# A change to a kernel

A Trainium2 kernel in Tile. Each change is traced through the code before it is run; then its result is given, and at the end why.

## The inputs

From the reference program:

~~~python
D_MODEL = 1024
BATCH = 1
SEQ = 1024
DEPTH = 1
D_MIX = D_MODEL
D_RWKV = D_MIX // 2
D_CONV = D_MIX - D_RWKV
HEAD_DIM = 64
N_RWKV_HEADS = D_RWKV // HEAD_DIM
N_CONV_GROUPS = D_CONV // HEAD_DIM
W_LORA = 32
A_LORA = 32
V_LORA = 32
G_LORA = 96
CONV_WIDTH = 31
FFN_CONV_WIDTH = 3
D_FF = 2816
GLU_COLS = 2 * D_CONV
RWKV_COLS = 3 * D_RWKV + W_LORA + A_LORA + G_LORA
COLS_FIRST = GLU_COLS + RWKV_COLS
COLS_REST = COLS_FIRST + V_LORA
RMS_EPS = 1e-6
LN_EPS = 1e-5
GN_EPS = 64e-5
kernel_name = "rwkv7_conformer_hymba_convffn_trunk"
_drawn_inputs = setup_inputs
def setup_inputs(seed: int = 0) -> dict:
    key = jax.random.key(seed)
    ks = iter(jax.random.split(key, 40))
    f32 = jnp.float32
    def nrm(shape, scale):
        return jax.random.normal(next(ks), shape, f32) * scale
    def unif(shape, lo, hi):
        return jax.random.uniform(next(ks), shape, f32, lo, hi)
    L, Lr = DEPTH, DEPTH - 1
    return {
        "x": nrm((BATCH, SEQ, D_MODEL), 1.0),
        "w_in_first": nrm((D_MODEL, COLS_FIRST), D_MODEL ** -0.5),
        "mu_first": unif((RWKV_COLS,), 0.0, 1.0),
        "w_in_rest": nrm((Lr, D_MODEL, COLS_REST), D_MODEL ** -0.5),
        "mu_rest": unif((Lr, RWKV_COLS + V_LORA), 0.0, 1.0),
        "vres_v0": nrm((Lr, D_RWKV), 0.5),
        "vres_up": nrm((Lr, V_LORA, D_RWKV), 0.1),
        "decay_w0": unif((L, D_RWKV), -6.0, 1.0),
        "decay_up": nrm((L, W_LORA, D_RWKV), 0.1),
        "iclr_a0": nrm((L, D_RWKV), 0.5),
        "iclr_up": nrm((L, A_LORA, D_RWKV), 0.1),
        "gate_up": nrm((L, G_LORA, D_RWKV), G_LORA ** -0.5),
        "k_k": 0.85 + nrm((L, D_RWKV), 0.05),
        "k_a": 1.0 + nrm((L, D_RWKV), 0.05),
        "r_k": nrm((L, N_RWKV_HEADS, HEAD_DIM), 0.1),
        "lnx_g": 1.0 + nrm((L, D_RWKV), 0.05),
        "lnx_b": nrm((L, D_RWKV), 0.01),
        "cconv_w": nrm((L, CONV_WIDTH, D_CONV), CONV_WIDTH ** -0.5),
        "cconv_b": nrm((L, D_CONV), 0.01),
        "cln_g": 1.0 + nrm((L, D_CONV), 0.05),
        "cln_b": nrm((L, D_CONV), 0.01),
        "w_out": nrm((L, D_MIX, D_MODEL), D_MIX ** -0.5),
        "norm_pre_mix": 1.0 + nrm((L, D_MODEL), 0.05),
        "norm_post_mix": 1.0 + nrm((L, D_MODEL), 0.05),
        "norm_pre_ffn": 1.0 + nrm((L, D_MODEL), 0.05),
        "norm_post_ffn": 1.0 + nrm((L, D_MODEL), 0.05),
        "ffn_up": nrm((L, D_MODEL, 2 * D_FF), D_MODEL ** -0.5),
        "ffn_conv_w": nrm((L, FFN_CONV_WIDTH, 2 * D_FF), FFN_CONV_WIDTH ** -0.5),
        "ffn_conv_b": nrm((L, 2 * D_FF), 0.01),
        "ffn_down": nrm((L, D_FF, D_MODEL), D_FF ** -0.5),
    }
def setup_inputs(seed=0):
    import zlib
    import numpy as np
    out = dict(_drawn_inputs(seed))
    spreads = {}
    factors = {'decay_up': 3.732, 'lnx_b': 8.0, 'cconv_b': 4.803, 'cln_b': 8.0, 'ffn_conv_b': 7.022}
    for name, (base, spread) in spreads.items():
        noise = np.random.default_rng([zlib.crc32(name.encode()), seed]).standard_normal(out[name].shape)
        drawn = base * np.exp(spread * noise) if base else spread * noise
        out[name] = __import__('jax').numpy.asarray(drawn.astype(out[name].dtype))
    for name, factor in factors.items():
        out[name] = (out[name] * factor).astype(out[name].dtype)
    return out
~~~

## The kernel

This version passes the check below. Parts that the changes do not touch are left out, as marked.

~~~python
import math
from contextlib import ExitStack, contextmanager
from itertools import islice
from types import SimpleNamespace
import numpy as np
import concourse.bacc as bacc
import concourse.bass as bass
import concourse.mybir as mybir
import concourse.tile as tile
from concourse.bass_utils import run_bass_kernel_spmd
F32 = mybir.dt.float32
F32R = mybir.dt.float32r
BF16 = mybir.dt.bfloat16
AF = mybir.ActivationFunctionType
ALU = mybir.AluOpType
AX = mybir.AxisListType
PSUM = bass.MemoryType.PSUM
DRAM = bass.MemoryType.DRAM
P = 128
SEQ = 1024
D = 1024
KT = D // P
HALF = 512
QUARTER = 256
CH = 64
NCH = QUARTER // CH
NH = 8
D_RWKV = 512
D_CONV = 512
W_LORA = 32
A_LORA = 32
G_LORA = 96
CONV_W = 31
D_FF = 2816
FT = D_FF // P
GLU = 2 * D_CONV
RMS_EPS = 1e-6
LN_EPS = 1e-5
GN_EPS = 64e-5
DECAY = math.exp(-0.5)
BUFS = {"v": 2, "gd": 1, "pt": 4, "kk": 1, "l8": 5, "ca": 6, "ck": 5, "r": 2,
        "bvg": 2, "mixr": 1, "co": 5, "po": 2, "c": 4, "t2": 2}
EARLY, EVERY = 8, 3
PRIO = {"first": -1000, "top": 500, "rwkv": 1000, "norm": 200000, "conv": 300000, "proj": 400000}
PARAMS = [
    ("mu_r", 4), ("mu_k", 4), ("mu_v", 4), ("mu_wa", 1), ("mu_g", 1),
    ("k_k", 4), ("k_a", 4), ("r_k", 4), ("lnx_g", 4), ("lnx_b", 4),
    ("w0", 4), ("a0", 4), ("cb", 4), ("cln_g", 4), ("cln_b", 4),
    ("pre_mix", 8), ("pre_ffn", 8), ("cw", 4 * CONV_W),
    ("fw", 3 * 2 * FT), ("fb", 2 * FT),
]
POFF = {}
_o = 0
# ... lines 54 to 56 left out
NPAR = _o
CONSTS = [("ident", 128), ("blk", 128), ("mask", 65), ("scan", 256)]
COFF = {}
# ... lines 60 to 63 left out
NCONST = _o
def constants():
    c = np.zeros((P, NCONST), np.float32)
    def put(name, v):
        c[:, COFF[name][0]:COFF[name][1]] = v
    i = np.arange(P)
    put("ident", np.eye(P))
    put("blk", (i[:, None] // 64) == (i[None, :] // 64))
    put("mask", (i[:, None] % CH) <= np.arange(-1, CH)[None, :])
    put("scan", (np.arange(QUARTER) % CH != 0)[None, :])
    return c
class Trunk:
    def __init__(self, ctx, tc, a):
        self.ctx, self.tc, self.nc, self.a = ctx, tc, tc.nc, a
        self.at = dict(PRIO)
        self.n = 0
    def nm(self, s):
        self.n += 1
        return f"{s}_{self.n}"
    @contextmanager
    def stream(self, name):
        old, self.tc.cur_priority = self.tc.cur_priority, self.at[name]
        yield
        self.at[name], self.tc.cur_priority = self.tc.cur_priority, old
    def bank(self, tag="pb"):
        return self.psum.tile([P, 512], F32, tag=tag, bufs=self.banks[tag], name=self.nm(tag))
    def tl(self, tag, shape, dt=F32):
        return self.mix.tile(shape, dt, tag=tag, bufs=BUFS[tag], name=self.nm(tag))
    def par(self, name, j, n=P):
        c = POFF[name] + j
        return self.params[:n, c:c + 1]
    def con(self, name):
        return self.const[:, COFF[name][0]:COFF[name][1]]
    def mm(self, out, lhsT, rhs, start=True, stop=True, skip=False):
        return self.nc.tensor.matmul(out, lhsT, rhs, start=start, stop=stop, skip_group_check=skip)
    def after(self, i, first):
        self.tc.add_manual_dep(
            i.ins, first.ins.name,
            mybir.DependencyInfo(mybir.DependencyClass.NoSync, mybir.DependencyReason.DATA),
            reason="the bank's first matmul clears it")
    def transpose(self, out, in_, n=P):
        self.nc.tensor.transpose(out, in_, self.con("ident")[:n, :n])
    def rstd(self, out, ssum, scale, eps, tag="var"):
        n = out.shape[1]
        v = self.small.tile([P, 8], F32, tag=tag, bufs=2, name=self.nm("var"))
        self.nc.vector.tensor_scalar(v[:, :n], ssum, scale, eps, ALU.mult, ALU.add)
        self.nc.gpsimd.tensor_tensor(out, v[:, :n], self.mhalf[:, :n], ALU.pow)
    def split(self, hi, lo, src, pool=False):
        eng = self.nc.gpsimd if pool else self.nc.vector
        return self.nc.scalar.copy(hi, src), eng.tensor_tensor(lo, src, hi.bitcast(F32), ALU.subtract)
    def weight(self, src, shape, held=False):
        with self.tc.high_priority():
            raw = self.wp.tile(shape, F32, tag="wr", bufs=3, name=self.nm("wr"))
            self.nc.sync.dma_start(raw, src)
            if held:
                hi, lo = (self.hp.tile(shape, F32R, tag="h", name=self.nm("w")) for _ in range(2))
            else:
                hi, lo = (self.wp.tile(shape, F32R, tag=t, bufs=2, name=self.nm(t)) for t in ("wh", "wl"))
            self.split(hi, lo, raw, True)
        return hi, lo
    def setup(self):
        nc, tc, ctx, a = self.nc, self.tc, self.ctx, self.a
        pool = lambda name, **kw: ctx.enter_context(tc.tile_pool(name=name, bufs=1, **kw))
        self.cp = pool("const")
        self.small = ctx.enter_context(tc.tile_pool(name="small", bufs=4))
        self.wp = ctx.enter_context(tc.tile_pool(name="wp", bufs=1))
        self.hp = ctx.enter_context(tc.tile_pool(name="hp", bufs=2 * KT))
        self.dp = pool("dram", space=DRAM)
        self.rowp = pool("rowp")
        cp = self.cp
        self.params = cp.tile([P, NPAR], F32, name="params")
        self.const = cp.tile([P, NCONST], F32, name="const")
# ... lines 136 to 139 left out
        self.mhalf = cp.tile([P, 8], F32, name="mhalf")
        nc.gpsimd.memset(self.mhalf, -0.5)
        self.mixd = self.dp.tile([SEQ, D], F32, name="mixd")
        self.x1d = self.dp.tile([SEQ, D], F32, name="x1d")
        self.ssq = cp.tile([P, 8, 4], F32, name="ssq")
        self.ecarry = cp.tile([P, 2, EARLY, 2], F32, name="ecarry")
    def setup_mixer(self, ctx):
        nc, tc, a = self.nc, self.tc, self.a
        pool = lambda name, bufs=1: ctx.enter_context(tc.tile_pool(name=name, bufs=bufs))
        cp = pool("mconst")
        self.mix = pool("mix")
        self.psum = ctx.enter_context(tc.tile_pool(name="psum", bufs=1, space=PSUM))
        self.banks = {"pb": 2, "pc": 1, "pe": 2}
        self.xs = [self.psum.tile([P, 512], F32, name=f"xs{g}") for g in range(2)]
        self.wa = cp.tile([P, HALF], F32, name="wa")
        self.dw = cp.tile([P, 16 + 1024], F32, name="dw")
        nc.gpsimd.memset(self.dw[0:64, 528:1040], 0.0)
        self.Y = self.psum.tile([P, 512], F32, name="Y")
        self.lora = cp.tile([P, 2, D_RWKV], F32, name="lora")
        nc.sync.dma_start(self.lora, a["lora"])
        n = POFF["k_k"]
        self.omu = cp.tile([P, n], F32, name="omu")
        nc.vector.tensor_scalar(self.omu, self.params[:, :n], -1.0, 1.0, ALU.mult, ALU.add)
        self.hw0 = cp.tile([P, 8], F32, name="hw0")
        nc.vector.tensor_scalar(self.hw0, self.params[:, POFF["w0"]:POFF["w0"] + 8], 0.5, None, ALU.mult)
        self.ka = cp.tile([P, 8], F32, name="ka")
# ... lines 166 to 170 left out
        self.carry = cp.tile([P, n], F32, name="carry")
        self.ccarry = cp.tile([P, 4, CONV_W - 1], F32, name="ccarry")
    def channels(self, rows, gname, hs, toks, tags=("pn",), diags=None):
        nc = self.nc
        n = len(rows) * P
# ... lines 176 to 192 left out
    def pairs(self, what):
        return [tuple(self.hp.tile([P, HALF], F32R, tag="h", name=self.nm(what)) for _ in range(2))
                for _ in range(KT)]
    def load_rows(self, h, rows):
        for t, row in enumerate(rows):
            rs = slice(h * HALF + t * P, h * HALF + (t + 1) * P)
            for j in range(2):
                self.nc.sync.dma_start(row[j], self.a["x"][rs, j * 512:(j + 1) * 512])
    def norm_rows(self, rows):
        nc = self.nc
        for t, row in enumerate(rows):
            ss = self.small.tile([P, 4], F32, tag="ss", name=self.nm("ss"))
            if t % 2:
                bs = self.small.tile([P, 4, 6], F32, tag="gn", bufs=3, name=self.nm("bs"))[:, 0:2]
# ... lines 207 to 218 left out
    def project(self, src, m, hs):
        ps = self.bank()
        for j in range(2):
            wh, wl = self.weight(src[j], [P, 4, m])
            for kk in range(4):
                hi, lo = hs[4 * j + kk]
                first, last = j == 0 and kk == 0, j == 1 and kk == 3
                self.mm(ps[:m], wh[:, kk], hi, start=first, stop=False)
                self.mm(ps[:m], wh[:, kk], lo, start=False, stop=False)
                self.mm(ps[:m], wl[:, kk], hi, start=False, stop=last)
        return ps
    def shift(self, ps, out, mu, h, n=P):
        nc = self.nc
        m = self.params[:n, mu:mu + 1]
        with self.tc.high_priority():
            nc.scalar.activation(out, ps[:n], AF.Copy, scale=self.omu[:n, mu:mu + 1])
            if h == 1:
                nc.vector.scalar_tensor_tensor(
                    out[:, 0:1], self.carry[:n, mu:mu + 1], m, out[:, 0:1], ALU.mult, ALU.add)
            else:
                nc.vector.tensor_copy(self.carry[:n, mu:mu + 1], ps[:n, HALF - 1:HALF])
            nc.vector.scalar_tensor_tensor(
                out[:, 1:], ps[:n, :HALF - 1], m, out[:, 1:], ALU.mult, ALU.add)
    def wa_in(self, h, hs, st):
        nc = self.nc
        ps = self.project(self.a["w_wa"], 64, hs)
        wa = self.wa[0:64]
        self.shift(ps, wa, POFF["mu_wa"], h, 64)
        nc.scalar.activation(wa[:W_LORA], wa[:W_LORA], AF.Tanh)
        st["wa"] = wa
    def gate_in(self, h, hs, st):
        nc = self.nc
        ps = self.project(self.a["w_g"], G_LORA, hs)
        g = self.tl("gd", [G_LORA, HALF])
        self.shift(ps, g, POFF["mu_g"], h, G_LORA)
        nc.scalar.activation(g, g, AF.Tanh, scale=0.5)
        nc.vector.tensor_scalar(g, g, 0.5, 0.5, ALU.mult, ALU.add)
        st["g"] = g
    def rkv_in(self, h, hs, st, name):
        name, pp = name
        j = "rkv".index(name)
        if name == "v":
            t = self.tl("v", [P, 2, HALF])
        else:
            t = self.row("row", 4).rearrange("p (l t) -> p l t", l=2)
        for l in range(2):
            i = 4 * j + 2 * pp + l
            self.shift(self.project(self.a["w_in"][i], P, hs), t[:, l], POFF["mu_r"] + i, h)
        st[name, pp] = t
    def glu_in(self, h, hs, st, i):
        nc, a = self.nc, self.a
        ps2 = self.project(a["w_in"][16 + i], P, hs)
        c = self.tl("c", [P, CONV_W - 1 + HALF])
        with self.tc.high_priority():
            nc.scalar.activation(c[:, CONV_W - 1:], ps2, AF.Tanh, scale=0.5)
        ps1 = self.project(a["w_in"][12 + i], P, hs)
        if h == 0:
            nc.gpsimd.memset(c[:, :CONV_W - 1], 0.0)
        else:
            nc.gpsimd.tensor_copy(c[:, :CONV_W - 1], self.ccarry[:, i])
        with self.tc.high_priority():
            nc.vector.scalar_tensor_tensor(c[:, CONV_W - 1:], c[:, CONV_W - 1:], 1.0, ps1, ALU.add, ALU.mult)
        if h == 0:
            nc.gpsimd.tensor_copy(self.ccarry[:, i], c[:, HALF:])
        st["c", i] = c
    def conv(self, st, i):
        nc = self.nc
        c, co, acc = st["c", i], self.tl("co", [P, HALF]), self.bank("pc")
        st["co", i] = co
        w = lambda j: self.par("cw", i * CONV_W + j)
        nc.scalar.activation(acc, c[:, :HALF], AF.Identity, scale=w(0), bias=self.par("cb", i))
        for j in range(1, CONV_W):
            out = co if j == CONV_W - 1 else acc
            nc.vector.scalar_tensor_tensor(out, c[:, j:j + HALF], w(j), acc, ALU.mult, ALU.add)
    def conv_norm(self, st):
        nc = self.nc
        co = [st["co", i] for i in range(4)]
        for t in range(4):
            sl = slice(t * P, (t + 1) * P)
            ps = self.bank("pe")
            for i in range(4):
                self.transpose(ps[:, i * P:(i + 1) * P], co[i][:, sl])
            bs = self.small.tile([P, 6], F32, tag="cs", name=self.nm("bs"))
            nc.vector.bn_stats(bs, ps)
            mv = self.small.tile([P, 4], F32, tag="cs", name=self.nm("mv"))
            nc.vector.bn_aggr(mv[:, 0:2], bs)
            self.rstd(mv[:, 2:3], mv[:, 1:2], 1.0, LN_EPS, "cv")
            xn = self.tl("t2", [P, D_CONV])
            nc.vector.tensor_scalar(xn, ps, mv[:, 0:1], mv[:, 2:3], ALU.subtract, ALU.mult)
            ps = self.bank("pe")
            for i in range(4):
                self.transpose(ps[:, i * P:(i + 1) * P], xn[:, i * P:(i + 1) * P])
            for i in range(4):
                nc.scalar.activation(co[i][:, sl], ps[:, i * P:(i + 1) * P], AF.Silu,
                                     bias=self.par("cln_b", i), scale=self.par("cln_g", i))
    def elementwise(self, q, st):
        nc = self.nc
        off = (q % 2) * QUARTER
        tok = slice(off, off + QUARTER)
        w3 = lambda t: t.rearrange("p l (c t) -> p l c t", c=NCH)
        flat = lambda t: t.rearrange("p l t -> p (l t)")
        temp = lambda: self.tl("pt", [P, 2, QUARTER])
        halves = [slice(l * QUARTER, (l + 1) * QUARTER) for l in range(2)]
        w = SimpleNamespace(off=off, st=st, GD=[], bon=[], R=[], CA=[], CK=[], bv=[])
        w.GE = self.small.tile([P, NCH, NH], F32, tag="GE", bufs=2, name=self.nm("GE"))
        w.AR, w.BK = (self.tl("l8", [P, 4, NCH, 2, CH]) for _ in range(2))
        kk4 = self.tl("kk", [P, 4, QUARTER])
        for pp in range(2):
            k, kk = st["k", pp][:, :, tok], kk4[:, 2 * pp:2 * pp + 2]
            ss = self.bank("pe")
            for l in range(2):
                nc.scalar.activation(kk[:, l], k[:, l], AF.Square, scale=self.par("k_k", 2 * pp + l))
            self.mm(ss, self.con("blk"), flat(kk))
            nc.vector.tensor_scalar(flat(kk), ss, 1e-24, None, ALU.max)
        nc.scalar.activation(kk4, kk4, AF.Ln)
        nc.scalar.activation(kk4, kk4, AF.Exp, scale=-0.5)
        for pp in range(2):
            r, k = (st[n, pp][:, :, tok] for n in "rk")
            ar, bk = w.AR[:, 2 * pp:2 * pp + 2], w.BK[:, 2 * pp:2 * pp + 2]
            kk, sg, aa, e = kk4[:, 2 * pp:2 * pp + 2], temp(), temp(), temp()
            wf, av = self.bank("pe"), self.bank("pe")
            for l in range(2):
                p = 2 * pp + l
                cs = slice(p * P, (p + 1) * P)
                so = halves[l]
                self.mm(wf[:, so], self.lora[:W_LORA, 0, cs], st["wa"][:W_LORA, tok])
                self.mm(av[:, so], self.lora[W_LORA:64, 0, cs], st["wa"][W_LORA:, tok])
                nc.scalar.activation(sg[:, l], wf[:, so], AF.Tanh, bias=self.hw0[:, p:p + 1], scale=0.5)
                nc.scalar.activation(aa[:, l], av[:, so], AF.Tanh, bias=self.hw0[:, 4 + p:5 + p], scale=0.5)
            nc.vector.tensor_scalar(flat(sg), flat(sg), 1.0, None, ALU.add)
            for l in range(2):
                nc.vector.tensor_tensor_scan(sg[:, l], self.con("scan"), sg[:, l], 0.0, ALU.mult, ALU.add)
                nc.vector.scalar_tensor_tensor(kk[:, l], k[:, l], self.par("k_k", 2 * pp + l), kk[:, l],
                                               ALU.mult, ALU.mult)
            nc.scalar.activation(e, sg, AF.Exp, scale=-0.5 * DECAY)
# ... lines 354 to 357 left out
            gd = self.small.tile([P, 2 * NCH], F32, tag="gd", bufs=4, name=self.nm("gd"))
# ... lines 359 to 377 left out
    def scores(self, w, j):
        nc = self.nc
        AR, BK = w.AR, w.BK
# ... lines 381 to 384 left out
        for c in (2 * j, 2 * j + 1):
            CA = self.tl("ca", [P, NH, CH])
# ... lines 387 to 397 left out
    def keys(self, w):
# ... lines 399 to 403 left out
        for c in range(NCH):
# ... lines 405 to 407 left out
            CK = self.tl("ck", [P, NH, CH])
            w.CK.append(CK)
            nc.scalar.copy(CK, ps.rearrange("p (h t) -> p h t", h=NH))
        w.RT = RT = self.tl("l8", [P, NCH * NH, CH])
        nc.gpsimd.memset(RT[32:64, :, 0:32], 0.0)
        rv = RT.rearrange("p (c q d) t -> p d q c t", c=NCH, q=4)
        for hd in range(2):
# ... lines 415 to 417 left out
    def bonus(self, w):
        nc = self.nc
        st, off = w.st, w.off
        for j in range(2):
# ... lines 422 to 425 left out
            for pp in range(2):
                nc.vector.tensor_tensor(b[:, 2 * pp:2 * pp + 2],
                                        bo[:, pp * 256:(pp + 1) * 256].rearrange("p (l t) -> p l t", l=2),
                                        st["v", pp][:, :, off + j * P:off + (j + 1) * P], ALU.mult)
            w.bv.append(b)
    def inverses(self, w):
# ... lines 432 to 442 left out
        for j in range(1, 15):
            n = 15 - j
            tmp = self.small.tile([P, 56], F32, tag="sub", bufs=1, name=self.nm("sub"))
# ... lines 446 to 449 left out
    def merge(self, w):
        nc = self.nc
        Lq, RT = w.L, w.RT
        up = self.dw[64:128, 528:1040].rearrange("p (u j) -> p u j", j=16)
        for g in range(2):
            gs = slice(32 * g, 32 * g + 32)
            nc.vector.transpose(up[gs].rearrange("p u j -> p j u"),
                                self.dw[gs, 16:1040].rearrange("p (i j) -> p j i", j=32)[:, 0:16])
            for e in range(2):
                o = 16 * (1 - e)
                c = 32 * g + 16 * e
                w.mark = nc.vector.transpose(
                    RT[gs, :, c:c + 16].rearrange("p u i -> p i u"),
                    self.dw[64 * e + 32 * g:64 * e + 32 * g + 32, o:o + 512].rearrange("p (i j) -> p i j", i=16))
        ps, yp = self.bank("pe"), self.bank("pe")
        U = NCH * NH
        for u in range(U):
            for g in range(2):
                gs = slice(32 * g, 32 * g + 32)
                self.mm(ps[gs, u * 16:(u + 1) * 16], Lq[64 + 32 * g:96 + 32 * g, u, gs], up[gs, u])
        xv = self.dw[0:64, 0:512]
        nc.scalar.copy(xv, ps[0:64])
        for u in range(U):
            for g in range(2):
                gs = slice(32 * g, 32 * g + 32)
                self.mm(yp[32 * g:32 * g + 16, u * 16:(u + 1) * 16], xv[gs, u * 16:(u + 1) * 16],
                        RT[gs, u, 32 * g + 16:32 * g + 32])
        for g in range(2):
            rows = slice(32 * g, 32 * g + 16)
            nc.scalar.copy(RT[rows, :, 32 * g + 16:32 * g + 32], yp[rows].rearrange("p (u j) -> p u j", j=16))
        for b in range(2):
            tp = self.bank("pe")
            us = slice(16 * b, 16 * b + 16)
            for u in range(16):
                self.transpose(tp[0:32, u * 32:(u + 1) * 32], RT[0:32, 16 * b + u, 0:32], 32)
            nc.scalar.copy(Lq[64:96, us, 0:32], tp[0:32].rearrange("p (u j) -> p u j", j=32))
        lv = Lq.rearrange("p (c q d) t -> p d q c t", c=NCH, q=4)
        heads = lambda t: t.rearrange("p (u t) -> p u t", u=8)
        for c in range(NCH):
            tm = heads(self.dw[32:64, 256 * (c % 2):256 * (c % 2) + 256])
            ps = self.xs[c % 2]
            us = slice(8 * c, 8 * c + 8)
            for u in range(8):
                g = 8 * c + u
                self.mm(ps[32:64, u * 32:(u + 1) * 32], Lq[64:96, g, 32:64], Lq[64:96, g, 0:32])
            nc.scalar.copy(tm, heads(ps[32:64, 0:256]))
            for u in range(8):
                self.mm(ps[0:32, u * 32:(u + 1) * 32], tm[:, u], RT[32:64, 8 * c + u, 32:64])
            nc.scalar.copy(RT[0:32, us, 32:64], heads(ps[0:32, 0:256]))
            if c % 2:
                cs = slice(c - 1, c + 1)
                for hd in range(2):
                    nc.scalar.copy(lv[64:128, hd, :, cs], w.AR[64 * hd:64 * hd + 64, :, cs, 0])
    def values(self, w, c):
        R = w.R[c]
        for g in range(2):
            ps = self.xs[g][0:64, 256:512]
            for l in range(2):
                self.transpose(ps[:, l * P:(l + 1) * P],
                               w.st["v", g][:, l, w.off + c * CH:w.off + (c + 1) * CH])
            self.nc.scalar.copy(R[0:64, 4 * g:4 * g + 4], ps.rearrange("p (h t) -> p h t", h=4))
    def recurrence(self, w, c, mixr, last):
        nc = self.nc
        Lq, RT, R, CA, CK, Y = w.L, w.RT, w.R[c], w.CA[c], w.CK[c], self.Y
        yr = slice(64 * (c % 2), 64 * (c % 2) + 64)
        heads = lambda t: t.rearrange("p (h t) -> p h t", t=CH)
        if not last:
            nxt = self.tl("r", [P, NH, CH])
            if c == NCH - 1:
                self.R = nxt
            else:
                w.R.append(nxt)
        first = None
        for g in range(2):
            hs = range(4 * g, 4 * g + 4)
            gs = slice(4 * g, 4 * g + 4)
            xs = self.xs[g]
            o = lambda h, b=0: slice(b + (h % 4) * CH, b + (h % 4 + 1) * CH)
            for h in hs:
                self.mm(xs[0:64, o(h)], Lq[:, c * NH + h], R[:, h])
            for h in hs:
                i = self.mm(Y[yr, h * CH:(h + 1) * CH], RT[64:128, c * NH + h], R[64:128, h],
                            start=first is None, stop=False, skip=True)
                if first is None:
                    first = i
                else:
                    self.after(i, first)
            XG = self.small.tile([P, 4, CH], F32, tag="XG", bufs=2, name=self.nm("XG"))
            nc.scalar.copy(XG[0:64], heads(xs[0:64, 0:256]))
            if not last:
                nc.gpsimd.tensor_tensor(XG[64:128], R[64:128, gs],
                                        w.GE[64:128, c, gs].unsqueeze(2).broadcast_to([64, 4, CH]), ALU.mult)
            for h in hs:
                self.mm(xs[64:128, o(h)], RT[0:64, c * NH + h], XG[0:64, h % 4])
            nc.scalar.copy(R[64:128, gs], heads(xs[64:128, 0:256]))
            if not last:
                for h in hs:
                    self.mm(xs[64:128, o(h, 256)], CK[:, h], R[:, h])
                nc.vector.tensor_tensor(nxt[64:128, gs], heads(xs[64:128, 256:512]), XG[64:128], ALU.add)
            for h in hs:
                self.mm(Y[yr, h * CH:(h + 1) * CH], CA[:, h], R[:, h], start=False, stop=True, skip=True)
        if c % 2:
            o = w.off + (c - 1) * CH
            nc.scalar.copy(mixr[:, :, o:o + P], Y.rearrange("p (a t) -> p a t", a=4))
    def finish(self, w, j, mixr):
        nc = self.nc
        ts = slice(w.off + j * P, w.off + (j + 1) * P)
        ms = mixr[:, :, ts]
        y = ms.rearrange("p a (b t) -> p a b t", b=2)
        y2 = self.bank("pe").rearrange("p (a b t) -> p a b t", a=4, b=2)
        s = self.small.tile([P, 3, 4, 2], F32, tag="gn", name=self.nm("gn"), bufs=3)
        bc = lambda t: t.unsqueeze(3).broadcast_to([P, 4, 2, CH])
        f8 = lambda t: t.rearrange("p a b -> p (a b)")
        nc.vector.tensor_reduce(s[:, 0], y, AX.X, ALU.add)
        nc.vector.tensor_scalar(s[:, 0], s[:, 0], -1.0 / CH, None, ALU.mult)
        nc.vector.tensor_tensor(y, y, bc(s[:, 0]), ALU.add)
        nc.scalar.activation(y2, y, AF.Square)
        nc.vector.tensor_reduce(s[:, 1], y2, AX.X, ALU.add)
        self.rstd(f8(s[:, 2]), f8(s[:, 1]), 1.0 / CH, GN_EPS, "gv")
        nc.vector.tensor_tensor(y, y, bc(s[:, 2]), ALU.mult)
        ps, gp = self.bank("pe"), self.bank("pe")
        for p in range(4):
            o = slice(p * P, (p + 1) * P)
            self.transpose(ps[:, o], ms[:, p])
        for p in range(4):
            o = slice(p * P, (p + 1) * P)
            self.mm(gp[:, o], self.lora[:G_LORA, 1, o], w.st["g"][:, ts])
        for p in range(4):
            nc.scalar.activation(ms[:, p], ps[:, p * P:(p + 1) * P], AF.Identity,
                                 bias=self.par("lnx_b", p), scale=self.par("lnx_g", p))
        nc.vector.tensor_tensor(ms, ms, w.bv[j], ALU.add)
        nc.vector.tensor_tensor(ms, ms, gp.rearrange("p (a t) -> p a t", a=4), ALU.mult)
    def w_out(self, h, mixr, co):
        nc = self.nc
        if h == 0:
            acts = self.pairs("m")
        else:
            acts = []
            for _ in range(2):
                two = [self.tl("l8", [P, 4, HALF], F32R) for _ in range(2)]
                acts += [tuple(b[:, k] for b in two) for k in range(4)]
        for k in range(KT):
            self.split(*acts[k], mixr[:, k] if k < 4 else co[k - 4])
        def evac(ch, pss, post):
            for b, ps in enumerate(pss):
                o = self.tl("t2", [P, 512])
                junk = self.small.tile([P, 256], BF16, tag="jk", bufs=1, name=self.nm("jk"))
                with self.tc.high_priority():
                    nc.vector.tensor_tensor(
                        o.rearrange("p (t c) -> p t c", t=2), ps.rearrange("p (t c) -> p t c", t=2),
                        post.unsqueeze(1).broadcast_to([P, 2, 256]), ALU.mult)
                    for t in range(2):
                        tt = 4 * h + 2 * b + t
                        c = slice(t * 256, (t + 1) * 256)
                        nc.scalar.activation(junk, ps[:, c], AF.Square, accum_out=self.ssq[:, tt, ch:ch + 1])
                r = h * HALF + b * 256
                nc.sync.dma_start(
                    self.mixd[r:r + 256, ch * 256:(ch + 1) * 256].rearrange("(t p) c -> p t c", t=2),
                    o.rearrange("p (t c) -> p t c", t=2))
        for ch in range(4):
            post = self.tl("po", [P, 256])
            nc.sync.dma_start(post, self.a["post_mix"][:, ch * 256:(ch + 1) * 256].broadcast_to([P, 256]))
            pss = [self.bank(), self.bank()]
            first = [None, None]
            for k2 in range(KT // 2):
                wh, wl = self.weight(self.a["w_out"][ch, k2], [P, 2, 256])
                for t in range(4):
                    for kk in range(2):
                        k = 2 * k2 + kk
                        hi, lo = acts[k]
                        s = slice(t * P, (t + 1) * P)
                        out = pss[t // 2][:, (t % 2) * 256:(t % 2 + 1) * 256]
                        start = k == 0 and t % 2 == 0
                        i = self.mm(out, hi[:, s], wh[:, kk], start=start, stop=False, skip=True)
                        if start:
                            first = i
                        elif k == 0 and kk == 0:
                            self.after(i, first)
                        self.mm(out, hi[:, s], wl[:, kk], start=False, stop=False, skip=True)
                        self.mm(out, lo[:, s], wh[:, kk], start=False, stop=k == KT - 1, skip=True)
            evac(ch, pss, post)
    def setup_ffn(self, ctx):
        nc, tc = self.nc, self.tc
        pool = lambda name, bufs=1: ctx.enter_context(tc.tile_pool(name=name, bufs=bufs))
        cp = pool("fconst")
        self.psum = ctx.enter_context(tc.tile_pool(name="psum2", bufs=1, space=PSUM))
# ... lines 636 to 639 left out
        self.post_ffn = cp.tile([P, D], F32, name="post_ffn")
        nc.sync.dma_start(self.post_ffn, self.a["post_ffn"].broadcast_to([P, D]))
        self.fcarry = cp.tile([P, 2, FT, 2], F32, name="fcarry")
        self.fss = cp.tile([P, 8, 2], F32, name="fss")
    def row(self, tag, n):
        return (self.rowp if tag == "row" else self.nrowp).tile([P, D], F32, tag=tag, bufs=n, name=self.nm(tag))
    def norm_ffn(self, h, row, piece, hs, ahead=2, tags=("pn",), dg=None):
        nc = self.nc
        rows, diags = [], []
        cut = lambda c: slice(c * 512, (c + 1) * 512)
        def channels(tp):
            if not tp:
                hs.extend(self.pairs("f"))
            ts = slice(2 * tp, 2 * tp + 2)
            self.channels(rows[ts], "pre_ffn", hs, slice(tp * 256, (tp + 1) * 256), tags, diags[ts] or None)
        r = self.small.tile([P, 8], F32, tag="nr", bufs=1, name=self.nm("nr"))
        sf = self.small.tile([P, 4, 4], F32, tag="sf", bufs=1, name=self.nm("sf"))
        nc.vector.tensor_reduce(r[:, 0:4], self.ssq[:, 4 * h:4 * h + 4], AX.X, ALU.add)
        self.rstd(r[:, 4:8], r[:, 0:4], 1.0 / D, RMS_EPS)
        for t in range(4):
            if t == ahead:
                channels(0)
            tt = 4 * h + t
            rs = slice(tt * P, (tt + 1) * P)
            x, s = row(), sf[:, t]
            nc.sync.dma_start(x, self.a["x"][rs])
            for c in range(2):
                m = piece()
                nc.sync.dma_start(m, self.mixd[rs, cut(c)])
                nc.vector.scalar_tensor_tensor(x[:, cut(c)], m, r[:, 4 + t:5 + t], x[:, cut(c)], ALU.mult, ALU.add)
                nc.scalar.activation(m, x[:, cut(c)], AF.Square, accum_out=s[:, c:c + 1])
            nc.sync.dma_start(self.x1d[rs], x)
            nc.vector.tensor_tensor(s[:, 2:3], s[:, 0:1], s[:, 1:2], ALU.add)
            self.rstd(s[:, 3:4], s[:, 2:3], 1.0 / D, RMS_EPS)
            if dg is None:
                nc.scalar.activation(x, x, AF.Copy, scale=s[:, 3:4])
            else:
                nc.vector.tensor_scalar(dg[:, t], self.con("ident"), s[:, 3:4], None, ALU.mult)
                diags.append(dg[:, t])
            rows.append((x[:, :512], x[:, 512:]))
            yield
        channels(1)
    def ffn_pair(self, h, hs, i, temp, out=None):
        nc = self.nc
        accs = []
# ... lines 685 to 705 left out
    def act_pair(self, src):
        hi = self.ap.tile([P, HALF], F32R, tag="act", name=self.nm("ahi"))
        lo = self.ap.tile([P, HALF], F32R, tag="act", name=self.nm("alo"))
        return (hi, lo), self.split(hi, lo, src)
    def ffn_up(self, h, hs, side, every, early=()):
        temp = lambda: self.f2p.tile([P, HALF], F32, tag="f2", name=self.nm("acc"))
        acts = [self.act_pair(e)[0] for e in early]
        for i in range(len(early), FT):
            pair, marks = self.act_pair(self.ffn_pair(h, hs, i, temp))
            acts.append(pair)
            if (i - len(early)) % every == every - 1:
                with self.tc.issue_after(marks[0].ins), self.tc.issue_after(marks[1].ins):
                    next(side, None)
        return acts
    def ffn_out(self, tt, f, x):
        nc = self.nc
        rs = slice(tt * P, (tt + 1) * P)
        s = self.small.tile([P, 2], F32, tag="ss", name=self.nm("ss"))
        nc.vector.tensor_tensor(s[:, 0:1], self.fss[:, tt, 0:1], self.fss[:, tt, 1:2], ALU.add)
        self.rstd(s[:, 1:2], s[:, 0:1], 1.0 / D, RMS_EPS)
        for c in range(2):
            cs = slice(c * 512, (c + 1) * 512)
            nc.vector.scalar_tensor_tensor(x[:, cs], f[:, cs], s[:, 1:2], x[:, cs], ALU.mult, ALU.add)
            nc.sync.dma_start(self.a["out"][rs, cs], x[:, cs])
    def ffn_down(self, h, acts, out):
        nc = self.nc
        rows = [None] * 4
        def evac(t, ch, ps):
            tt = 4 * h + t
            if ch == 0:
                rows[t] = self.row("row", 4), self.row("nrow", 4)
                nc.sync.dma_start(rows[t][1], self.x1d[tt * P:(tt + 1) * P])
            f, x = rows[t]
            cs = slice(ch * 512, (ch + 1) * 512)
            junk = self.f2p.tile([P, 512], F32, tag="f2", name=self.nm("junk"))
            with self.tc.high_priority():
                nc.scalar.activation(junk, ps, AF.Square, accum_out=self.fss[:, tt, ch:ch + 1])
                nc.vector.tensor_tensor(f[:, cs], ps, self.post_ffn[:, cs], ALU.mult)
                if ch:
                    out(tt, f, x)
        def mms(ps, k, t, wh, wl):
            hi, lo = acts[k]
            s = slice(t * P, (t + 1) * P)
            self.mm(ps, hi[:, s], wh, start=k == 0, stop=False)
            self.mm(ps, hi[:, s], wl, start=False, stop=False)
            self.mm(ps, lo[:, s], wh, start=False, stop=k == FT - 1)
        for ch in range(2):
# ... lines 753 to 763 left out
    def run(self):
        self.setup()
        sts = [{}, {}]
# ... lines 767 to 769 left out
        with ExitStack() as ctx:
            self.setup_ffn(ctx)
            h1 = []
            norm = self.norm_ffn(1, lambda: self.row("nrow", 4),
                                 lambda: self.f2p.tile([P, HALF], F32, tag="f2", name=self.nm("m")), h1, 3)
            acts = self.ffn_up(0, h0, islice(norm, 3), EVERY, early)
            list(norm)
            outs = []
            self.ffn_down(0, acts, lambda *a: outs.append(a))
            acts = self.ffn_up(1, h1, (self.ffn_out(*a) for a in outs), 2)
            self.ffn_down(1, acts, self.ffn_out)
    def mixer(self, sts):
        nc, tc = self.nc, self.tc
        W = [None] * 4
        mixes = [None] * 2
        def project(h, hs, names):
            with self.stream("proj"):
                for n in names.split():
                    if n == "w":
                        self.wa_in(h, hs, sts[h])
                    elif n == "g":
                        self.gate_in(h, hs, sts[h])
                    elif n[0] == "u":
                        self.glu_in(h, hs, sts[h], int(n[1]))
                    else:
                        self.rkv_in(h, hs, sts[h], (n[0], int(n[1])))
        def elementwise(q):
            with self.stream("rwkv"):
                W[q] = self.elementwise(q, sts[q // 2])
        def chunk(q, c):
            with self.stream("rwkv"):
                if c == 0:
                    W[q].R.append(self.R)
                self.values(W[q], c)
                self.recurrence(W[q], c, mixes[q // 2], q == 3 and c == NCH - 1)
        def step(fn, q, *args):
            if q < 4:
                with self.stream("rwkv"):
                    fn(W[q], *args)
        def prepare(q):
            c = lambda i: chunk(q - 1, i) if q else None
            f = lambda i: step(self.finish, q - 1, i, mixes[(q - 1) // 2]) if q else None
            c(0)
            step(self.scores, q, 0)
            step(self.scores, q, 1)
            c(1)
            step(self.inverses, q)
            c(2)
            f(0)
            c(3)
            step(self.keys, q)
            f(1)
            if q != 2:
                step(self.bonus, q)
        def conv(h, i, behind=None):
            with ExitStack() as gate, self.stream("conv"):
                if behind is not None:
                    gate.enter_context(tc.issue_after(behind.ins))
                self.conv(sts[h], i)
        def conv_norm(h):
            with self.stream("conv"):
                self.conv_norm(sts[h])
        def channels(rows, hs):
            with self.stream("norm"):
                self.channels(rows, "pre_mix", hs, slice(0, HALF), ("pe", "pb", "pb"))
        cut = lambda t: (t[:, :512], t[:, 512:])
        with self.stream("norm"):
            two = [self.tl("l8", [P, 2, D]) for _ in range(2)]
            rows = [cut(two[t // 2][:, t % 2]) for t in range(4)]
            with self.stream("first"):
                self.load_rows(0, rows)
            self.norm_rows(rows)
        hs = self.pairs("h")
        channels(rows, hs)
        self.R = self.tl("r", [P, NH, CH])
        nc.vector.memset(self.R[64:128], 0.0)
        project(0, hs, "k0 w k1 r0 r1")
        with self.stream("norm"):
            two = self.tl("mixr", [P, 2, D])
            rows = [cut(two[:, t]) for t in range(2)]
            rows += [tuple(self.tl(n, [P, 512]) for _ in range(2)) for n in ("ck", "co")]
            self.load_rows(1, rows)
            with tc.issue_after(self.mark_hi.ins), tc.issue_after(self.mark_lo.ins):
                self.norm_rows(rows)
        elementwise(0)
        project(0, hs, "v0 v1 g")
        prepare(0)
        step(self.merge, 0)
        elementwise(1)
        project(0, hs, "u0 u1")
        conv(0, 0)
        conv(0, 1, W[0].mark)
        project(0, hs, "u2 u3")
        hs = self.pairs("h")
        channels(rows, hs)
        mixes[0] = self.tl("mixr", [P, 4, HALF])
        prepare(1)
        project(1, hs, "k0 k1 w r0 r1")
        step(self.merge, 1)
        elementwise(2)
        conv(0, 2, W[1].mark)
        conv(0, 3, W[1].mark)
        conv_norm(0)
        project(1, hs, "u0 u1 u2 u3")
        prepare(2)
        project(1, hs, "v0 v1 g")
        step(self.bonus, 2)
        step(self.merge, 2)
        elementwise(3)
        conv(1, 0)
        conv(1, 1)
        with self.stream("proj"):
            self.w_out(0, mixes[0], [sts[0]["co", i] for i in range(4)])
        mixes[1] = self.tl("mixr", [P, 4, HALF])
        prepare(3)
        step(self.merge, 3)
        with self.stream("top"):
            h0 = []
            dg = self.tl("kk", [P, 4, QUARTER]).rearrange("p a (b t) -> p (a b) t", b=2)
            list(self.norm_ffn(0, lambda: self.row("row", 4), lambda: self.tl("pt", [P, HALF]), h0, 2,
                               ("pe", "pb", "pb"), dg))
        conv(1, 2, W[3].mark)
        conv(1, 3, self.mark_hi)
        conv_norm(1)
        early = []
        with self.stream("proj"):
            for i in range(0, EARLY, 2):
                two = self.row("row", 4)
                for l in range(2):
                    early.append(self.ffn_pair(0, h0, i + l, lambda: self.tl("pt", [P, HALF]),
                                               two[:, l * HALF:(l + 1) * HALF]))
        prepare(4)
        with self.stream("proj"):
            self.w_out(1, mixes[1], [sts[1]["co", i] for i in range(4)])
        return h0, early
def pack(ins):
    f = lambda n: np.asarray(ins[n], np.float32)
    out = {}
    out["x"] = f("x").reshape(SEQ, D)
    w = f("w_in_first")
    def kmajor(cols):
        m = cols.shape[1]
        return np.ascontiguousarray(cols.reshape(2, 4, P, m).transpose(0, 2, 1, 3))
    q0 = GLU
    starts = [q0 + i * P for i in range(12)] + [i * P for i in range(8)]
    out["w_in"] = np.stack([kmajor(w[:, s:s + P]) for s in starts])
    o3 = q0 + 3 * D_RWKV
    out["w_wa"] = kmajor(w[:, o3:o3 + W_LORA + A_LORA])
    out["w_g"] = kmajor(w[:, o3 + W_LORA + A_LORA:])
    lora = np.zeros((P, 2, D_RWKV), np.float32)
    lora[:W_LORA, 0] = f("decay_up")[0]
    lora[W_LORA:W_LORA + A_LORA, 0] = f("iclr_up")[0]
    lora[:G_LORA, 1] = f("gate_up")[0]
    out["lora"] = lora
    def rows(m, nk):
        return np.ascontiguousarray(m.reshape(nk, P, 2, 512).transpose(2, 0, 1, 3))
    out["w_out"] = np.ascontiguousarray(
        f("w_out")[0].reshape(KT // 2, 2, P, 4, 256).transpose(3, 0, 2, 1, 4))
    out["ffn_down"] = rows(f("ffn_down")[0], FT)
    up = f("ffn_up")[0]
    out["ffn_up"] = np.ascontiguousarray(up.reshape(2, 4, P, 2 * FT, P).transpose(3, 0, 2, 1, 4))
    mu = f("mu_first")
    def pad(v):
        r = np.zeros(P, np.float32)
        r[:v.size] = v
        return r
    o = 3 * D_RWKV
    vals = {
        "mu_r": mu[:512], "mu_k": mu[512:1024], "mu_v": mu[1024:1536],
        "mu_wa": pad(mu[o:o + 64]), "mu_g": pad(mu[o + 64:]),
        "k_k": f("k_k")[0], "k_a": f("k_a")[0], "r_k": f("r_k")[0].reshape(-1),
        "lnx_g": f("lnx_g")[0], "lnx_b": f("lnx_b")[0], "w0": f("decay_w0")[0], "a0": f("iclr_a0")[0],
        "cb": f("cconv_b")[0], "cln_g": f("cln_g")[0], "cln_b": f("cln_b")[0],
        "pre_mix": f("norm_pre_mix")[0], "pre_ffn": f("norm_pre_ffn")[0],
        "cw": f("cconv_w")[0].reshape(CONV_W, 4, P).transpose(1, 0, 2).reshape(-1),
        "fw": f("ffn_conv_w")[0].reshape(-1), "fb": f("ffn_conv_b")[0],
    }
    out["params"] = np.ascontiguousarray(
        np.concatenate([vals[n].reshape(c, P) for n, c in PARAMS]).T)
    out["consts"] = constants()
    out["post_mix"] = f("norm_post_mix")
    out["post_ffn"] = f("norm_post_ffn")
    return out
def build(nc, arrays):
    a = {n: nc.dram_tensor(n, v.shape, F32, kind="ExternalInput").ap() for n, v in arrays.items()}
    a["out"] = nc.dram_tensor("out", (SEQ, D), F32, kind="ExternalOutput").ap()
    with tile.TileContext(nc, schedule_with_timeline_sim=True) as tc, ExitStack() as ctx:
        Trunk(ctx, tc, a).run()
def kernel(**inputs):
    arrays = pack(inputs)
    nc = bacc.Bacc("TRN2", target_bir_lowering=False, num_devices=1)
    build(nc, arrays)
    res = run_bass_kernel_spmd(nc, [arrays], core_ids=[0])
    return np.asarray(res.results[0]["out"]).reshape(np.shape(inputs["x"]))
~~~

## The check

Each version is built for the chip and then run in the instruction-level simulator with its race detector on. The run must end, and the outputs must be finite and agree with the reference within bounds. A version can fail by a data race, a semaphore race, a deadlock, NaN or inf, wrong values, a read of memory that it has not written, or a refusal by the build. The simulator fills memory that was never written with NaN and refuses most reads of bytes that still belong to an earlier tile. Tile gives a tile its slot at its first write; tiles of one tag take their slots in the order in which the code first writes them, while other ready work may be reordered; a deadlock over slots is found when the kernel is built.

## Change 1, to the kernel above

~~~diff
--- before.py
+++ after.py
@@ -38,10 +38,10 @@
 LN_EPS = 1e-5
 GN_EPS = 64e-5
 DECAY = math.exp(-0.5)
-BUFS = {"v": 2, "gd": 1, "pt": 4, "kk": 1, "l8": 5, "ca": 6, "ck": 5, "r": 2,
-        "bvg": 2, "mixr": 1, "co": 5, "po": 2, "c": 4, "t2": 2}
+BUFS = {"v": 2, "gd": 1, "pt": 4, "kk": 1, "l8": 5, "ca": 7, "ck": 7, "r": 2,
+        "bvg": 2, "mixr": 1, "co": 4, "po": 1, "c": 3, "t2": 2}
 EARLY, EVERY = 8, 3
-PRIO = {"first": -1000, "top": 500, "rwkv": 1000, "norm": 200000, "conv": 300000, "proj": 400000}
+PRIO = {"first": -1000, "top": 100000, "rwkv": 1000, "norm": 200000, "conv": 300000, "proj": 400000}
 PARAMS = [
     ("mu_r", 4), ("mu_k", 4), ("mu_v", 4), ("mu_wa", 1), ("mu_g", 1),
     ("k_k", 4), ("k_a", 4), ("r_k", 4), ("lnx_g", 4), ("lnx_b", 4),
@@ -295,7 +295,7 @@
         co = [st["co", i] for i in range(4)]
         for t in range(4):
             sl = slice(t * P, (t + 1) * P)
-            ps = self.bank("pe")
+            ps = self.bank("pc")
             for i in range(4):
                 self.transpose(ps[:, i * P:(i + 1) * P], co[i][:, sl])
             bs = self.small.tile([P, 6], F32, tag="cs", name=self.nm("bs"))
@@ -305,7 +305,7 @@
             self.rstd(mv[:, 2:3], mv[:, 1:2], 1.0, LN_EPS, "cv")
             xn = self.tl("t2", [P, D_CONV])
             nc.vector.tensor_scalar(xn, ps, mv[:, 0:1], mv[:, 2:3], ALU.subtract, ALU.mult)
-            ps = self.bank("pe")
+            ps = self.bank("pc")
             for i in range(4):
                 self.transpose(ps[:, i * P:(i + 1) * P], xn[:, i * P:(i + 1) * P])
             for i in range(4):
@@ -487,7 +487,7 @@
         heads = lambda t: t.rearrange("p (u t) -> p u t", u=8)
         for c in range(NCH):
             tm = heads(self.dw[32:64, 256 * (c % 2):256 * (c % 2) + 256])
-            ps = self.xs[c % 2]
+            ps = self.bank("pe")
             us = slice(8 * c, 8 * c + 8)
             for u in range(8):
                 g = 8 * c + u
~~~

### Trace

1. The diff, in order.
   - `BUFS`: ca 6→7, ck 5→7, co 5→4, po 2→1, c 4→3.
   - `PRIO["top"]`: 500→100000, which is the stream of half 0's `norm_ffn`.
   - `conv_norm`: both `ps` banks move from tag `pe` (2 banks) to `pc` (1 bank).
   - `merge`, last loop: `ps` moves from `self.xs[c % 2]` to a fresh `pe` bank.

2. SBUF bytes per partition. ca is [P, 8, 64] F32 = 2048, so +2048. ck is +4096, co is −2048, and po [P, 256] is −1024. c is [P, 542] = 2168, padded to 2176, so −2176. The net is +896 bytes. The full total cannot be formed because `setup` and others are partly left out, and the growth is small.

3. `merge` on `pe`. For each c, eight matmuls write ps[32:64, 0:256], `nc.scalar.copy(tm, ...)` reads exactly that, eight matmuls write ps[0:32, 0:256], and a copy reads that. The two writes lie in different 32-partition quadrants, so neither start clears the other's bits. For c=0..3 the two `pe` slots alternate, and each is released by its last copy. Nothing unwritten is read.

4. `conv_norm` on the single `pc` bank. Per t, the first `ps` is last read by the `tensor_scalar` that writes xn. The second `ps` is written by transposes that need xn, so the first tile is already dead. The second is read by four Silu activations, then t+1 begins. Does `conv` hold `pc` meanwhile? `conv(0,3)` ends with its j=30 instruction reading acc and writing co, and `conv_norm(0)` follows it in code. This closes, provided each `conv` can finish its last instruction.

5. That proviso depends on tag `co`, now 4 slots. The first writes in code order are:
   - rows tiles A, B from `for n in ("ck", "co")`
   - C = conv(0,0), D = conv(0,1), E = conv(0,2), F = conv(0,3)
   - G = conv(1,0), H = conv(1,1)

   A and B are free after `channels(rows, hs)`, so E and F take them. C, D, E, F are then all live, read last by `self.split(*acts[k], mixr[:, k] if k < 4 else co[k - 4])` in `w_out(0)`. So G needs that split to have run. G's first write is the j=30 `scalar_tensor_tensor` in `conv(1,0)`, which is also the last read of c(1,0). With 5 slots, F took A and G took B, with no such need.

6. Tag `c`, now 3 slots. c(1,0), c(1,1), c(1,2) follow the half 0 tiles, which are freed by conv(0,*). c(1,3), from `glu_in(1, ..., 3)`, is the fourth live tile of half 1. Its first write is `nc.scalar.activation(c[:, CONV_W - 1:], ps2, AF.Tanh, scale=0.5)`. It needs c(1,0) released, hence `conv(1,0)` finished, hence G's slot. With 4 slots it needed none of this.

7. Can the `w_out(0)` splits run before c(1,3)? With h == 0, `acts = self.pairs("m")` asks for 16 tiles of tag `h` from `hp`, whose `bufs=2 * KT` is 16. Half 1's `hs = self.pairs("h")` holds all 16. They are read by `project(1, hs, "u0 u1 u2 u3")` and then by `project(1, hs, "v0 v1 g")`. The m tiles get no slot until those projections have read hs.

8. Can those projections run without c(1,3)? u3's `ps2` takes one `pb` bank and is evacuated only by the Tanh into c(1,3). u3's `ps1` takes the other `pb` bank and is evacuated by the multiply into the same c tile. `self.banks` gives `pb` 2 banks. v0's `self.bank()` therefore finds none, and its matmuls, which read every hs tile, cannot be placed. The hs tiles stay live.

9. The ring:
   - c(1,3) waits for conv(1,0)'s last instruction.
   - That instruction waits for a co slot.
   - The slot waits for `w_out(0)`'s split of co[0].
   - The split waits for `h` slots.
   - Those slots wait for v0, v1 and g.
   - v0 waits for a `pb` bank held until c(1,3) is written.

   Does priority break it? No: same-tag first writes keep code order, and no other tile can be granted. `conv(1,0)` has no other output, since `out = co if j == CONV_W - 1`.

10. Remaining places. po=1: `post` for ch+1 waits for ch's evacuation multiplies, which do not depend on it. The larger ca and ck only loosen waits. `top` at 100000 alters order only. The `pc` tile of `conv(1,0)` would also stay held in the ring, so conv(1,1) stalls behind it.

11. Weighing. The ring of step 9 follows from the slot counts and the code order of the first writes and holds on every schedule: co=4 ties conv(1,0) to `w_out(0)`, and c=3 ties u3 to conv(1,0). The space growth of 896 bytes is only a remote possibility. The forecast is a deadlock over slots, found when the kernel is built.

Verdict before the run: it deadlocks (chance of passing: 3 in 100).

### Result

The version deadlocked.

~~~text
DeadlockException: Deadlock detected!
Tile po_747_4742 (needed by I-4743, InstDMACopy from kernel.py::611) is waiting for a slot of tag 'po' of pool 'mix' (bufs=1); all of that tag's slots are held by po_728_4606.
Tile row_879_5854 (needed by I-5855, InstDMACopy from kernel.py::665) is waiting for a slot of tag 'row' of pool 'rowp' (bufs=4); all of that tag's slots are held by row_401_2345, row_416_2426, row_438_2548, row_453_2629.
Tile m_712_4574 (needed by I-4590, InstTensorCopy from kernel.py::113) is waiting for a slot of tag 'h' of pool 'hp' (bufs=16); all of that tag's slots are held by h_314_1831, h_315_1832, h_316_1833, h_317_1834, h_318_1835, h_319_1836, h_320_1837, h_321_1838, h_322_1839, h_323_1840, h_324_1841, h_325_1842, h_326_1843, h_327_1844, h_328_1845, h_329_1846.
Tile pe_682_4173 (needed by I-4175, InstMatmult from kernel.py::98) is waiting for a slot of tag 'pe' of pool 'psum' (bufs=2); all of that tag's slots are held by pe_678_4155, pe_680_4161.
Tile c_574_3480 (needed by I-3519, InstTensorCopy from kernel.py::278) is waiting for a slot of tag 'c' of pool 'mix' (bufs=3); all of that tag's slots are held by c_529_3246, c_544_3324, c_559_3402.
Tile pc_711_4542 (needed by I-4543, InstActivation from kernel.py::289) is waiting for a slot of tag 'pc' of pool 'psum' (bufs=1); all of that tag's slots are held by pc_709_4509.
Tile pb_641_3951 (needed by I-3958, InstMatmult from kernel.py::98) is waiting for a slot of tag 'pb' of pool 'psum' (bufs=2); all of that tag's slots are held by pb_567_3443, pb_575_3482.
Tile wh_650_3994 (needed by I-3996, InstTensorCopy from kernel.py::113) is waiting for a slot of tag 'wh' of pool 'wp' (bufs=2); all of that tag's slots are held by wh_643_3954, wh_646_3972.
Tile wr_660_4051 (needed by I-4052, InstDMACopy from kernel.py::117) is waiting for a slot of tag 'wr' of pool 'wp' (bufs=3); all of that tag's slots are held by wr_649_3992, wr_652_4010, wr_657_4033.
[cut]
~~~

## Trying a fix

Step 9 found this ring: c_574 lacks a slot, pb_567 and pb_575 hold u3, pb_641 is v0, and m_712 waits on h_314 to h_329. The cut message shows no co line. Projecting u last frees hs before c(1,3) exists, without adding slots.

~~~diff
--- before.py
+++ after.py
@@ -871,7 +871,6 @@
         conv(0, 3, W[1].mark)
         conv_norm(0)
-        project(1, hs, "u0 u1 u2 u3")
         prepare(2)
-        project(1, hs, "v0 v1 g")
+        project(1, hs, "v0 v1 g u0 u1 u2 u3")
         step(self.bonus, 2)
         step(self.merge, 2)
~~~

u3 becomes the last reader of hs, and its two products fit the two pb banks before c(1,3) is written. Then hs dies, the w_out(0) splits run, conv(1,0) gets its co slot and c(1,3) follows. v0, v1 and g need only half 0's recurrence, which needs no half 1 u. No bytes are added. The 896 bytes of the change and left-out bank users remain risks; a pass is likely. Chance of passing: 80 in 100.

The patched version passed the check.

The run confirms that the reordered projections break the ring with the change's slot counts kept; the patched version was not run on a chip. The patch cures the fault and moves half 1's u projections from before `prepare(2)` to after it in the code. In the forecast, "need only half 0's recurrence" is false: v0, v1 and g also read hs, `bonus` reads half 0's v, and g's single `gd` slot is freed by `finish`.

## Why change 1 failed

The statement of Tile under "The check" decides the case: first writes within a tag keep code order, and each needs a free slot. So v0's bank had to come after u3's, and the `h` tiles lived until v0, v1 and g had read them. Before the change, five `co` slots let `conv(1, 0)` finish without `w_out(0)`, and four `c` slots gave u3 its tile without `conv(1, 0)`.

On a chip. The build stops while the instructions are being ordered, so no program exists and nothing reaches a chip.

The trace in hindsight. The forecast was right. Steps 5 to 9 decided it.

Step 6 takes the Tanh as the first write of c(1,3), which is the code order. The message names an `InstTensorCopy` as the one waiting, and its line, 278 by the diff's line numbers, is the Pool copy from `self.ccarry`. Either way the same tile lacks a slot.

Step 5's release of the two row tiles rests on `channels` and `norm_rows`, partly left out. Space was left open in step 2; the patched version keeps the same slot counts and passes, so the net 896 bytes fit.

Step 8 holds for the code order that it traced. The patched version turns that order round: u3's products are the last to read hs, and they need only their two banks for it.

To carry over. When a change lowers `bufs`, count for each tag the tiles live at the next first write and follow what releases them across pools, PSUM banks included. The order of the first writes counts as much as the number of slots: here `co` at 4 and `c` at 3 deadlock with the u projections before v0, v1 and g, and pass with them after.
